# A change to a kernel

A Trainium2 kernel in Tile for eight cores. Each change is traced through the code before it is run; then its result is given, and at the end why.

## The inputs

From the reference program:

~~~python
D_MODEL = 1024
BATCH = 1
SEQ = 512
DEPTH = 2
GRID_W = 64
CTX_LEN = 256
Q_BLOCK = 128
ROPE_THETA = 10000.0
EPS = 1e-6
GQA_HEADS = 6
GQA_KV_HEADS = 2
GQA_HEAD_DIM = 64
GQA_WIDTH = GQA_HEADS * GQA_HEAD_DIM
DIFF_HEADS = 4
DIFF_QK_DIM = 32
DIFF_V_DIM = 64
DIFF_WIDTH = DIFF_HEADS * DIFF_V_DIM
MLA_HEADS = 6
MLA_NOPE = 64
MLA_ROPE = 32
MLA_V = 64
MLA_Q_RANK = 192
MLA_KV_RANK = 128
MLA_WIDTH = MLA_HEADS * MLA_V
MIX_WIDTH = GQA_WIDTH + DIFF_WIDTH + MLA_WIDTH
IN_SIZES = (
    GQA_HEADS * GQA_HEAD_DIM,
    GQA_KV_HEADS * GQA_HEAD_DIM,
    GQA_KV_HEADS * GQA_HEAD_DIM,
    2 * DIFF_HEADS * DIFF_QK_DIM,
    2 * DIFF_HEADS * DIFF_QK_DIM,
    DIFF_HEADS * DIFF_V_DIM,
    MLA_Q_RANK,
    MLA_KV_RANK,
    MLA_ROPE,
    GQA_WIDTH,
    DIFF_WIDTH,
    MLA_WIDTH,
)
IN_COLS = int(sum(IN_SIZES))
IN_SPLITS = tuple(int(s) for s in np.cumsum(IN_SIZES)[:-1])
DEEPNORM_ALPHA = (2.0 * DEPTH) ** 0.25
DEEPNORM_BETA = (8.0 * DEPTH) ** -0.25
def setup_float32(seed: int = 0) -> dict:
    key = jax.random.key(0)
    ks = jax.random.split(key, 21)
    def nrm(k, shape, s):
        return jax.random.normal(k, shape, jnp.float32) * s
    def gain(k, shape):
        return 1.0 + 0.02 * jax.random.normal(k, shape, jnp.float32)
    return {
        "x": nrm(ks[0], (BATCH, SEQ, D_MODEL), 1.0),
        "c": nrm(ks[1], (BATCH, D_MODEL), 1.0),
        "ctx": nrm(ks[2], (BATCH, CTX_LEN, D_MODEL), 1.0),
        "c_ctx": nrm(ks[3], (D_MODEL,), 1.0),
        "w_ada": nrm(ks[4], (DEPTH, D_MODEL, 3 * D_MODEL), 0.5 * D_MODEL ** -0.5),
        "b_ada": nrm(ks[5], (DEPTH, 3 * D_MODEL), 0.02),
        "w_in": nrm(ks[6], (DEPTH, D_MODEL, IN_COLS), D_MODEL ** -0.5),
        "gqa_q_g": gain(ks[7], (DEPTH, GQA_HEAD_DIM)),
        "gqa_k_g": gain(ks[8], (DEPTH, GQA_HEAD_DIM)),
        "diff_lq1": nrm(ks[9], (DEPTH, DIFF_QK_DIM), 0.1),
        "diff_lk1": nrm(ks[10], (DEPTH, DIFF_QK_DIM), 0.1),
        "diff_lq2": nrm(ks[11], (DEPTH, DIFF_QK_DIM), 0.1),
        "diff_lk2": nrm(ks[12], (DEPTH, DIFF_QK_DIM), 0.1),
        "diff_subln_g": gain(ks[13], (DEPTH, DIFF_V_DIM)),
        "mla_q_g": gain(ks[14], (DEPTH, MLA_Q_RANK)),
        "w_uq": nrm(ks[15], (DEPTH, MLA_Q_RANK, MLA_HEADS * (MLA_NOPE + MLA_ROPE)), MLA_Q_RANK ** -0.5),
        "mla_kv_g": gain(ks[16], (DEPTH, MLA_KV_RANK)),
        "w_ukv": nrm(ks[17], (DEPTH, MLA_KV_RANK, MLA_HEADS * (MLA_NOPE + MLA_V)), MLA_KV_RANK ** -0.5),
        "w_out": nrm(ks[18], (DEPTH, MIX_WIDTH, D_MODEL), DEEPNORM_BETA * MIX_WIDTH ** -0.5),
        "ln_g": gain(ks[19], (DEPTH, D_MODEL)),
        "ln_b": nrm(ks[20], (DEPTH, D_MODEL), 0.02),
    }
def setup_float32(seed=0):
    import zlib
    import numpy as np
    out = dict(_drawn_inputs(seed))
    spreads = {}
    factors = {'ctx': 6.198,
     'c_ctx': 3.474,
     'b_ada': 8.0,
     'gqa_q_g': 8.0,
     'gqa_k_g': 8.0,
     'diff_lq1': 8.0,
     'diff_lk1': 8.0,
     'diff_lq2': 8.0,
     'diff_lk2': 8.0,
     'diff_subln_g': 8.0,
     'mla_q_g': 8.0,
     'w_uq': 8.0,
     'mla_kv_g': 8.0,
     'w_ukv': 4.22}
    for name, (base, spread) in spreads.items():
        noise = np.random.default_rng([zlib.crc32(name.encode()), seed]).standard_normal(out[name].shape)
        drawn = base * np.exp(spread * noise) if base else spread * noise
        out[name] = __import__('jax').numpy.asarray(drawn.astype(out[name].dtype))
    for name, factor in factors.items():
        out[name] = (out[name] * factor).astype(out[name].dtype)
    return out
def setup_inputs():
    return {k: jnp.asarray(v).astype(jnp.bfloat16) for k, v in setup_float32(0).items()}
~~~

## The kernel

This version passes the check below. Parts that the changes do not touch are left out, as marked.

~~~python
import contextlib
import math
import numpy as np
import concourse.bass as bass
from concourse import mybir
F32 = mybir.dt.float32
BF = mybir.dt.bfloat16
FH = mybir.dt.float16
ALU = mybir.AluOpType
AF = mybir.ActivationFunctionType
AX = mybir.AxisListType
CORES = ("core_a", "core_b", "hbm")
# ... lines 13 to 15 left out
NT = 96
SRC = ((0, 64), (64, 96))
ET = mybir.EngineType
def input_shard_spec():
    return {
        "x": (None, CORES, None),
        "ctx": (None, CORES, None),
# ... lines 23 to 41 left out
def kernel(tc, ins, outs):
    nc = tc.nc
    V, A, G, T = nc.vector, nc.scalar, nc.gpsimd, nc.tensor
# ... lines 45 to 47 left out
    cp = es.enter_context(tc.tile_pool(name="cp", bufs=1))
    wp = es.enter_context(tc.tile_pool(name="wp", bufs=1))
    lp = es.enter_context(tc.tile_pool(name="lp", bufs=1))
    sp = es.enter_context(tc.tile_pool(name="sp", bufs=3))
    ps = es.enter_context(tc.psum_pool(name="ps", bufs=2))
    def psA(name, dt=F32):
        return ps.tile([128, 2, 512 if dt == F32 else 1024], dt, name=name, tag="A")
    def psT(name, dt=F32):
        return ps.tile([128, 512 if dt == F32 else 1024], dt, name=name, tag="T", bufs=1)
    def psH(name, dt=F32):
        return ps.tile([128, 512 if dt == F32 else 1024], dt, name=name, tag="H", bufs=1)
    def psO(name, dt=F32):
        return ps.tile([128, 512 if dt == F32 else 1024], dt, name=name, tag="O")
    def allgather(triples, stream):
        with tc.collective(replica_groups=groups, shared_outs=[t[0] for t in triples], sems=len(triples),
                           stream=stream) as cc:
            for sem, (dst, src, pat, sizes) in zip(cc.sems, triples):
                cc.remote_dma_broadcast_einops(dst, src, remote_sem=sem, repeat=pat, **({"sizes": sizes} if sizes else {}))
# ... lines 66 to 105 left out
    def load_g(i):
        dma(out=Wg[:], in_=win[i][:, :, 1760:2784])
# ... lines 108 to 113 left out
    def pace(after_ap, *tile_aps):
        for ap in tile_aps:
            G.tensor_copy(ap, after_ap)
# ... lines 117 to 120 left out
    dma(out=xb[64:96, :], in_=ins["ctx"][0])
# ... lines 122 to 128 left out
    G.memset(onesd[:], 1.0 / 256)
    ones1 = cp.tile([1, NT], BF, name="ones1")
    G.memset(ones1[:], 1.0)
    onet = cp.tile([128, 1], F32, name="onet")
    G.memset(onet[:], 1.0)
    epst = cp.tile([128, 1], F32, name="epst")
    G.memset(epst[:], EPS)
    QG = cp.tile([128, 6 * NT], FH, name="QG")
    V.memset(QG[:], 0.0)
# ... lines 138 to 156 left out
    def warm(n, bank=None):
        pw = (bank or psO)("pw")
        pw = pw[:, 0, :] if bank is psA else pw
        for _ in range(n):
            T.matmul(pw[:, 0:512], wrm[:, 0:128], wrm[:], start=True, stop=True)
    def split(src, hi, lo, eng=None):
        A.copy(hi, src)
        (eng or V).tensor_tensor(lo, src, hi, ALU.subtract)
    def rsqrt_act(out, in_, scale, p):
        A.activation(out, in_, AF.Ln, scale=scale, bias=epst[0:p, :])
        A.activation(out, out, AF.Exp, scale=-0.5)
    def sigmoid_act(out, in_, p):
        A.activation(out, in_, AF.Exp, scale=-1.0)
        A.activation(out, out, AF.Ln, bias=onet[0:p, :])
        A.activation(out, out, AF.Exp, scale=-1.0)
# ... lines 172 to 174 left out
    sigmoid_act(cf[:], pc[:, 0:16], 128)
    V.tensor_tensor(cf[:], cf[:], pc[:, 0:16], ALU.mult)
    csp = cp.tile([128, 2, 16], FH, name="csp")
    split(cf[:], csp[:, 0, :], csp[:, 1, :])
# ... lines 179 to 181 left out
    def mod_mm(i):
        hold0[i] = pm = psH(f"pm{i}")
        for t in range(3):
            o = pm[:, t * 4:t * 4 + 4]
            for k in range(8):
                T.matmul(o, wadas[i][:, k, t * 128:(t + 1) * 128], cview[:, k], start=(k == 0), stop=(k == 7))
    def mod_ev(i):
        pmv = hold0[i][:, 0:12].rearrange("p (t h s) -> p t h s", h=2, s=2)
        msum = cp.tile([128, 3, 2], F32, name=f"msum{i}")
        V.tensor_tensor(msum[:], pmv[:, :, 0, :], bada[:, i, :].unsqueeze(2).to_broadcast([128, 3, 2]), ALU.add)
        V.tensor_tensor(mmine[i][:], pmv[:, :, 1, :], msum[:], ALU.add)
# ... lines 193 to 205 left out
    def ln_finish(pst, n):
        mu2 = sp.tile([128, NT], F32, name="mu2", bufs=2)
        A.activation(mu2[:, 0:n], pst[:, 0:n], AF.Square, scale=0.25)
        mu = sp.tile([128, NT], F32, name="mu", bufs=2)
        A.mul(mu[:, 0:n], pst[:, 0:n], 0.25)
        va = sp.tile([128, NT], F32, name="va", bufs=2)
        V.scalar_tensor_tensor(va[:, 0:n], pst[:, n:2 * n], 4.0, mu2[:, 0:n], ALU.mult, ALU.subtract)
        V.tensor_scalar(va[:, 0:n], va[:, 0:n], 0.0, None, ALU.max)
        rs = sp.tile([128, NT], F32, name="rs", bufs=2)
        rsqrt_act(rs[:, 0:n], va[:, 0:n], 1.0, 128)
# ... lines 216 to 222 left out
    rsqrt_act(rs0[:], mv[:, 1:2], 1.0, NT)
    xh = lp.tile([NT, 1024], F32, name="xh", tag="U2")
    V.tensor_scalar(xh[:], xb[:], mv[:, 0:1], rs0[:], ALU.subtract, ALU.mult)
    warm(8)
    mod_mm(0)
# ... lines 228 to 231 left out
    mod_ev(0)
# ... lines 233 to 246 left out
    def make_tables(li, pcs):
# ... lines 248 to 260 left out
        A.copy(tb["kvg"][:], pcs[0:NT, a:b])
# ... lines 262 to 265 left out
    def make_tables2(li, pcl):
        lam_init = 0.8 - 0.6 * math.exp(-0.3 * li)
        tb["nlam"] = lp.tile([NT, 1], F32, name="nlam")
        lkv = sp.tile([NT, 64], F32, name="lkv", bufs=1)
        V.tensor_copy(lkv[:], pcl[0:NT, 64:128])
        lpr = sp.tile([NT, 2, 32], F32, name="lpr", bufs=1)
        V.tensor_tensor(lpr[:].rearrange("p a n -> p (a n)"), pcl[0:NT, 0:64], lkv[:], ALU.mult)
        ls = sp.tile([NT, 2], F32, name="ls")
        V.tensor_reduce(ls[:], lpr[:], AX.X, ALU.add)
        le = sp.tile([NT, 2], F32, name="le")
        A.activation(le[:], ls[:], AF.Exp)
        V.tensor_tensor(tb["nlam"][:], le[:, 1:2], le[:, 0:1], ALU.subtract)
# ... lines 278 to 282 left out
    def make_h(md, src, c0, c1, ctx_eng):
        sh, sc, _ = md
        n = c1 - c0
        for s, (ta, tb_) in enumerate(SRC):
# ... lines 287 to 289 left out
            e.tensor_tensor(o, src[:, :, ta:tb_], sc(c0, c1, s).unsqueeze(2).to_broadcast([128, n, w_]), ALU.mult)
            e.tensor_tensor(o, o, sh(c0, c1, s).unsqueeze(2).to_broadcast([128, n, w_]), ALU.add)
        A.copy(hh_[:, c0:c1, :], hf[:, c0:c1, :])
        G.tensor_tensor(hl_[:, c0:c1, :], hf[:, c0:c1, :], hh_[:, c0:c1, :], ALU.subtract)
    lnT = cp.tile([128, 32], F32, name="lnT")
    ax = cp.tile([128, 8, NT], F32, name="ax")
    def rope(dst, z, Ct, St, H, D, n):
        q = D // 4
        t1 = sp.tile([NT, 384], F32, name="rt1", bufs=2)
        t2 = sp.tile([NT, 384], F32, name="rt2", bufs=2)
# ... lines 300 to 307 left out
    def ssq(z, H, D, acc, n):
        junk = sp.tile([NT, 192], F32, name="junk", bufs=2)
        for h in range(H):
            A.activation(junk[0:n, 0:D], z[:, h * D:(h + 1) * D], AF.Square, accum_out=acc[:, h:h + 1])
    uqn = cp.tile([128, 2, 384], BF, name="uqn")
    wuk = cp.tile([128, 384], BF, name="wuk")
    hold = {}
    def weight_prep():
        G.tensor_copy(uqn[:].rearrange("p c (h d) -> p c h d", d=64),
                      wuq[:].rearrange("p c (h d) -> p c h d", d=96)[:, :, :, 0:64])
        pwk = psH("pwk", BF)
# ... lines 319 to 322 left out
        hold["pwk"] = pwk
    def weight_ev():
        A.copy(wuk[:], hold["pwk"][:, 0:384])
    for li in range(2):
        L1 = li == 0
        nq = NT if L1 else 64
# ... lines 329 to 331 left out
        if L1:
            pct, pct2 = tables_mm(0, psT("pcs")), tables_mm2(0, psH("pcl"))
            warm(4)
# ... lines 335 to 356 left out
        mqs = lp.tile([NT, 2, 192], FH, name="mqs")
        kss = sp.tile([NT, 4], F32, name="kss")
        krs = sp.tile([NT, 4], F32, name="krs")
        mKA = lp.tile([128, 5 * NT], FH, name="mKA")
        mKP = lp.tile([96, NT], FH, name="mKP")
        KA = lp.tile([128, 8, 3 * NT], FH, name="KA")
        KM = lp.tile([128, 8, 2 * NT], FH, name="KM")
        Vt = lp.tile([128, 6, 384], FH, name="Vt")
        Vm = lp.tile([128, 6, nv], FH, name=f"Vm{li}", tag="Vm")
        QS3 = lp.tile([NT, 256], FH, name="QS3")
        zqs = lp.tile([NT, 384], F32, name="zqs")
        ukvv = wukv[:].rearrange("p (h d) -> p h d", d=128)
        mq_t = [(c, (mqTa, mqTb)[c][:, j * nq:(j + 1) * nq]) for c in range(2) for j in range(2)]
        ssq(z1[:, 0:128], 2, 64, kss[:, 0:2], NT)
        rsqrt_act(krs[:, 0:2], kss[:, 0:2], 1.0 / 64, NT)
        rope(gk[:], z1[:, 0:128], tb["gCk"][:], tb["gSk"][:], 2, 64, NT)
        rope(KS[:, 1:3, :].rearrange("p a d -> p (a d)"), z2[:, 0:256], C32, S32, 8, 32, NT)
        V.tensor_tensor(KS[:, 0, :].rearrange("p (h d) -> p h d", d=64), gk[:].rearrange("p (h d) -> p h d", d=64),
                        krs[:, 0:2].unsqueeze(2).to_broadcast([NT, 2, 64]), ALU.mult)
        A.copy(mineA[:, 0:128], z1[:, 128:256])
        A.copy(mineA[:, 128:384], z2[:, 256:512])
        ptA = psT("ptA", FH)
        for s in (1, 2, 0):
            T.transpose(ptA[:, s * NT:(s + 1) * NT], KS[:, s, :], identh[0:NT, 0:NT])
        A.copy(mKA[:, 0:3 * NT], ptA[:, 0:3 * NT])
        allgather([(KA[:], mKA[:, 0:3 * NT], "R p f -> S p R f", None),
                   (Vt[:], mineA[:], "R (k t) c -> S (R t) k c", {"k": 6})], f"ka{li}")
        zq = psH("pzq")[0:nq, :]
        for k in range(8):
            T.matmul(zq[:, 0:384], hh_[:, k, 0:nq], Wq[:, k, 0:384], start=(k == 0), stop=(k == 7))
        rope(QS3[0:nq], zr[:, 0:256], C32s, S32s, 8, 32, nq)
        ssq(z3[:, 0:192], 1, 192, kss[:, 3:4], NT)
        ssq(z3[:, 192:320], 1, 128, kss[:, 2:3], NT)
        for a, b, w in ((2, 3, 128), (3, 4, 192)):
            A.activation(krs[:, a:b], kss[:, a:b], AF.Ln, scale=1.0 / w, bias=epst[0:NT, :])
        A.activation(krs[:, 2:4], krs[:, 2:4], AF.Exp, scale=-0.5)
        pt3 = psT("pt3", FH)
        for s in range(2):
            T.transpose(pt3[:, s * nq:(s + 1) * nq], QS3[0:nq, s * 128:(s + 1) * 128], identh[0:nq, 0:nq])
        warm(5, psA)
        p3v = pt3[:, 0:2 * nq].rearrange("p (s t) -> p s t", t=nq)
        rope(kpe[:], z3[:, 320:352], C32, S32, 1, 32, NT)
        for i in range(4):
            r = slice(32 * i, 32 * i + 32)
            V.tensor_copy(QD[r, 0:512].rearrange("p (s i t) -> p s i t", s=2, i=4)[:, :, i], p3v[r, :, 0:64])
        V.scalar_tensor_tensor(mqn[0:nq], z3[0:nq, 0:192], krs[0:nq, 3:4], tb["mqg"][0:nq], ALU.mult, ALU.mult)
        split(mqn[0:nq], mqs[0:nq, 0, :], mqs[0:nq, 1, :])
        A.copy(zqs[0:nq], zq[:, 0:384])
        V.scalar_tensor_tensor(kvn[:], z3[:, 192:320], krs[:, 2:3], tb["kvg"][:], ALU.mult, ALU.mult)
        split(kvn[:], KS[:, 3, :], KS[:, 4, :])
        split(kpe[:], KP[:, 0:32], KP[:, 32:64])
        G.tensor_copy(KP[:, 64:96], kpe[:])
        G.tensor_copy(mineB[:], KS[:, 3:5, :].rearrange("p a d -> p (a d)")[:, 0:nv])
        if L1:
            for i in range(4):
                r = slice(32 * i, 32 * i + 32)
                A.copy(QD[r, 512:768].rearrange("p (s i t) -> p s i t", s=2, i=4)[:, :, i], p3v[r, :, 64:96])
        def q0_pe():
            hold["pt4"] = pt4 = psT("pt4", FH)
            for j in range(2):
                T.transpose(pt4[:, j * nq:(j + 1) * nq], mqs[0:nq, j, 0:128], identh[0:nq, 0:nq])
            for j in range(2):
                T.transpose(pt4[0:64, (2 + j) * nq:(3 + j) * nq], mqs[0:nq, j, 128:192], identh[0:nq, 0:nq])
        def q0_ev():
            pt4 = hold["pt4"]
            V.tensor_copy(mqTa[:, 0:2 * nq], pt4[:, 0:2 * nq])
            V.tensor_copy(mqTb[0:64, 0:2 * nq], pt4[0:64, 2 * nq:4 * nq])
        def kb_pe():
            hold["ptB"] = ptB = psT("ptB", FH)
# ... lines 426 to 432 stand in the diff
            allgather([(KM[:], mKA[:, 3 * NT:5 * NT], "R p f -> S p R f", None),
                       (KPE[0:96], mKP[:], "R p f -> S p R f", None),
                       (Vm[:], mineB[:], "R (k t) c -> S (R t) k c", {"k": 6})], f"km{li}")
            if L1:
                pace(Vm[0:1, 0, 0:1], Wg[0:1, 0, 0:1])
                load_g(0)
                wadas[1] = load_wada(1)
                load_o(0)
        KAv = KA[:].rearrange("p r (s t) -> p r s t", t=NT)
        KMv = KM[:].rearrange("p r (s t) -> p r s t", t=NT)
        gq = lp.tile([NT, 384], F32, name="gq")
        gqt = lp.tile([NT, 384], F32, name="gqt")
        gqs = lp.tile([NT, 384], F32, name="gqs")
        qrs = sp.tile([NT, 6], F32, name="qrs")
        def gqa_pre():
            n = nq
            z = zqs[0:n]
            G.tensor_tensor(gqs[0:n], z, z, ALU.mult)
            g3 = gq[0:n].rearrange("p (h d) -> p h d", d=64)
            G.tensor_tensor(g3, z.rearrange("p (h d) -> p h d", d=64), tb["gCq"][0:n].unsqueeze(1).to_broadcast([n, 6, 64]), ALU.mult)
            t2v = gqt[0:n].rearrange("p (h f a q) -> p a h f q", h=6, f=2, a=2)
            zv = z.rearrange("p (h f a q) -> p a h f q", h=6, f=2, a=2)
            Sv = tb["gSq"][0:n].rearrange("p (f a q) -> p a f q", f=2, a=2)
            for ab in range(2):
                G.tensor_tensor(t2v[:, ab], zv[:, 1 - ab], Sv[:, ab].unsqueeze(1).to_broadcast([n, 6, 2, 16]), ALU.mult)
            G.tensor_tensor(gq[0:n], gq[0:n], gqt[0:n], ALU.add)
# ... lines 459 to 480 stand in the diff
        qnl = lp.tile([128, 3 * NT], FH, name="qnl")
        QAh = lp.tile([128, 6 * NT], FH, name="QAh")
        QAl = lp.tile([128, 6 * NT], FH, name="QAl")
        def mla_a_pe():
            uqv = wuq[:].rearrange("p c (h d) -> p c h d", d=96)
            hold["ppe"] = ppe = psO("ppe")
            hold["pnt"] = pnt = psO("pnt")
            for j in range(3):
                for n_, (c, l) in enumerate(mq_t):
# ... lines 490 to 497 stand in the diff
                for j in range(3):
# ... lines 499 to 520 stand in the diff
                A.copy(QP[0:96, 384:576].rearrange("p (h t) -> p h t", t=32), p5v[:, :, 64:96])
        GT = lp.tile([128, 2, 3 * NT], F32, name="GT")
        GB = lp.tile([NT, 256], F32, name="GB")
        def gate_T(j):
            pg = psH(f"pg{j}")
            for jj in range(3):
                c0 = jj * 128 + (640 if j else 0)
                o = pg[:, jj * nq:(jj + 1) * nq]
                hs = (hh_, hl_) if (L1 and j) else (hh_,)
                for k in range(8):
                    for n_, h in enumerate(hs):
# ... lines 532 to 551 stand in the diff
        def residual_prep():
            if L1:
                ptx = psH("ptx", BF)
                for k in range(8):
                    T.transpose(ptx[:, k * NT:(k + 1) * NT], xb[:, k * 128:(k + 1) * 128], identb[0:NT, 0:NT])
                hold["ptx"] = ptx
        def residual_ev():
            if L1:
                A.mul(ax[:], hold["ptx"][:, 0:8 * NT].rearrange("p (k t) -> p k t", t=NT), ALPHA)
        def lnT_pe():
            hold["pln"] = pln = psH("pln", BF)
            T.transpose(pln[:, 0:32], lnr[:], identb[0:32, 0:32])
        def lnT_ev():
            A.copy(lnT[:], hold["pln"][:, 0:32])
        def next_mods():
            if L1:
                malls[1] = mod_gather(1)
                pace(malls[1][0:1, 0, 0:1], Wkv[0:1, 0, 0:1], Wkv[0:1, 0, 256:257])
                load_kv(1, 0, 8)
                load_q(1)
        hhT = lp.tile([128, 8, NT], FH, name="hhT")
        hlT = lp.tile([128, 3, NT], FH, name="hlT")
        def keyord(kv, k0, k1):
            return kv.rearrange("p r (k t) -> p k r t", t=16)[:, k0:k1]
        def stage1(t):
            n, ctx = t["n"], t["ctx"]
            S = psA("S")
            if not ctx:
                for c in range(2):
                    ps_ = t["passes"]
                    for n_, (l, kv) in enumerate(ps_):
                        T.matmul(S[0:n, c, 0:384], l, keyord(kv, 3 * c, 3 * c + 3), start=(n_ == 0), stop=(n_ == len(ps_) - 1))
                Sv, nk, ax = S[0:n, :, 0:384], 768, AX.XY
            else:
                ps_ = t["passes"]
                for n_, (l, kv) in enumerate(ps_):
                    T.matmul(S[0:n, 0, 0:256], l, keyord(kv, 4, 6), start=(n_ == 0), stop=(n_ == len(ps_) - 1))
                Sv, nk, ax = S[0:n, 0, 0:256], 256, AX.X
            t["S"], t["nk"], t["ax"] = Sv, nk, ax
        def stage1m(t):
            n, Sv, nk, ax = t["n"], t["S"], t["nk"], t["ax"]
            mx = sp.tile([128, 1], F32, name="mx", bufs=4)
            V.tensor_reduce(mx[0:n], Sv, ax, ALU.max, negate=True)
            t["mx"] = mx
        def stage1e(t):
            n, Sv, nk, mx = t["n"], t["S"], t["nk"], t["mx"]
            P = sp.tile([128, 768], FH, name="P", bufs=3)
            l = sp.tile([128, 1], F32, name="l", bufs=4)
            Pd = P[0:n, 0:nk]
            if nk == 768:
                Pd = Pd.rearrange("p (a k) -> p a k", a=2)
            A.activation(Pd, Sv, AF.Exp, bias=mx[0:n], accum_out=l[0:n])
            t["P"], t["l"] = P, l
        def stage1b(t):
            n, P, l, nk = t["n"], t["P"], t["l"], t["nk"]
            nb = nk // 128
            t["nb"] = nb
            if "rl" in t:
                w = 32 if t["ctx"] else 64
                for a, o in enumerate(t["rl"]):
                    V.reciprocal(o, l[a * w:(a + 1) * w])
                t["Pn"] = P[0:n, 0:nk].rearrange("p (k f) -> p k f", f=128)
                return
            rl = sp.tile([128, 1], F32, name="rl", bufs=4)
            V.reciprocal(rl[0:n], l[0:n])
            Pn = sp.tile([128, 768], FH, name="Pn", bufs=3)
            V.tensor_scalar(Pn[0:n, 0:nk], P[0:n, 0:nk], rl[0:n], None, ALU.mult)
            t["Pn"] = Pn[0:n, 0:nk].rearrange("p (k f) -> p k f", f=128)
        def stage2(t):
            n, nb, Pn = t["n"], t["nb"], t["Pn"]
            pt = psT("ppt", FH)
            for kt in range(nb):
                T.transpose(pt[:, kt * n:(kt + 1) * n], Pn[:, kt], identh[0:n, 0:n])
            t["pt"] = pt
        def stage2e(t):
            n, nb, pt = t["n"], t["nb"], t["pt"]
            PT = sp.tile([128, 768], FH, name="PT", bufs=3)
            (V.tensor_copy if t["dve"] else A.copy)(PT[:, 0:nb * n], pt[:, 0:nb * n])
            t["PT"] = PT[:, 0:nb * n].rearrange("p (k q) -> p k q", q=n)
        def stage3(t):
            t["pv"](t["PT"], 4 if t["ctx"] else 0)
            if t.get("post"):
                t["post"]()
        def qcols(h0, nh, ctx):
            return (slice(None), slice(384 + h0 * 32, 384 + (h0 + nh) * 32) if ctx else slice(h0 * 64, (h0 + nh) * 64))
        acc = {}
        def gqa_tile(h0, nh, ctx):
            w = 32 if ctx else 64
            t0 = 64 if ctx else 0
            def pv(PT, k0):
                if "og" not in acc:
                    acc["og"] = psO("og")
                ogv = acc["og"][:, 0:3 * nq].rearrange("p (c t) -> p c t", t=nq)
                for a in range(nh):
                    h = h0 + a
                    b, g = (h % 2) * 64, h // 3
                    o = ogv[b:b + 64, h // 2, t0:t0 + w]
                    for kt in range(k0, 6):
                        T.matmul(o, Vt[:, kt, g * 64:g * 64 + 64], PT[:, kt - k0, a * w:(a + 1) * w],
                                 start=(kt == k0), stop=(kt == 5))
            return dict(n=nh * w, ctx=ctx, passes=[(QG[qcols(h0, nh, ctx)], KAv[:, :, 0, :])], pv=pv)
        def gqa_post():
            og = acc["og"]
            V.tensor_tensor(hhT[:, 0:3, 0:nq], og[:, 0:3 * nq].rearrange("p (c t) -> p c t", t=nq),
                            GT[:, 0, 0:3 * nq].rearrange("p (c t) -> p c t", t=nq), ALU.mult)
        RL = lp.tile([NT, 2, 4], F32, name="RL")
        def diff_tile(j, ctx):
            w = 32 if ctx else 64
            t0 = 64 if ctx else 0
            if ctx:
                lhs, slot, hs = QD[:, 512 + j * 128:640 + j * 128], 1 + j, range(4 * j, 4 * j + 4)
            else:
                lhs, slot, hs = QD[:, j * 128:(j + 1) * 128], 1 + j // 2, range(2 * j, 2 * j + 2)
            def pv(PT, k0):
                if "od" not in acc:
                    acc["od"] = psO("od")
                for a, hh in enumerate(hs):
                    hd, s = hh // 2, hh % 2
                    o = acc["od"][t0:t0 + w, s * 256 + hd * 64:s * 256 + hd * 64 + 64]
                    for kt in range(k0, 6):
                        T.matmul(o, PT[:, kt - k0, a * w:(a + 1) * w], Vt[:, kt, 128 + hd * 64:192 + hd * 64],
                                 start=(kt == k0), stop=(kt == 5))
            return dict(n=128, ctx=ctx, passes=[(lhs, KAv[:, :, slot, :])], pv=pv,
                        rl=[RL[t0:t0 + w, hh % 2, hh // 2:hh // 2 + 1] for hh in hs])
        def diff_post():
            od = acc["od"]
            V.tensor_scalar(RL[0:nq, 1, :], RL[0:nq, 1, :], tb["nlam"][0:nq], None, ALU.mult)
            dd = lp.tile([NT, 2, 256], F32, name="dd")
            V.tensor_tensor(dd[0:nq].rearrange("p s (h d) -> p s h d", d=64), od[0:nq, 0:512].rearrange("p (s h d) -> p s h d", s=2, d=64),
                            RL[0:nq].unsqueeze(3).to_broadcast([nq, 2, 4, 64]), ALU.mult)
            do = lp.tile([NT, 256], F32, name="do")
            G.tensor_tensor(do[0:nq], dd[0:nq, 0, :], dd[0:nq, 1, :], ALU.add)
            dq2 = lp.tile([NT, 256], F32, name="dq2")
            G.tensor_tensor(dq2[0:nq], do[0:nq], do[0:nq], ALU.mult)
            acc["do"], acc["dq2"] = do, dq2
# ... lines 687 to 701 stand in the diff
            pt6 = psH("pt6", FH)
# ... lines 703 to 709 stand in the diff
        OLl = lp.tile([128, 6, NT], FH, name="OLl")
        nhl = 2 if L1 else 1
        def mla_tile(h0, nh, ctx):
            w = 32 if ctx else 64
            t0 = 64 if ctx else 0
            c = qcols(h0, nh, ctx)
            def pv(PT, k0):
                key = "olc" if ctx else "oll"
                if key not in acc:
                    acc[key] = psO(key)
                o = acc[key][:, h0 * w:(h0 + nh) * w]
                for kt in range(k0, 6):
                    for hl in range(nhl):
                        T.matmul(o, Vm[:, kt, hl * 128:128 + hl * 128], PT[:, kt - k0, :],
                                 start=(kt == k0 and hl == 0), stop=(kt == 5 and hl == nhl - 1))
            return dict(n=nh * w, ctx=ctx, pv=pv,
                        passes=[(QAh[c], KMv[:, :, 0, :]), (QAh[c], KMv[:, :, 1, :]), (QAl[c], KMv[:, :, 0, :]),
                                (QP[c], KPE[:])])
        def mla_evac(ctx):
            w = 32 if ctx else 64
            t0 = 64 if ctx else 0
            v = acc["olc" if ctx else "oll"][:, 0:6 * w].rearrange("p (h t) -> p h t", t=w)
            if L1:
                split(v, OLh[:, :, t0:t0 + w], OLl[:, :, t0:t0 + w])
            else:
                A.copy(OLh[:, :, t0:t0 + w], v)
        def mla_fin():
            hold["om"] = om = psO("om")
            qs = (OLh, OLl)[0:nhl]
            for h in (0, 2, 4, 1, 3, 5):
                b = (h % 2) * 64
                o = om[b:b + 64, (h // 2) * nq:(h // 2 + 1) * nq]
                for n_, q in enumerate(qs):
                    T.matmul(o, ukvv[:, h, 64:128], q[:, h // 2 + 3 * (h % 2), 0:nq], start=(n_ == 0), stop=(n_ == nhl - 1))
        def mla_fin_ev():
            omv = hold["om"][:, 0:3 * nq].rearrange("p (c t) -> p c t", t=nq)
            gv = GT[:, 1, 0:3 * nq].rearrange("p (c t) -> p c t", t=nq)
            if L1:
                tm = lp.tile([128, 3, NT], F32, name="tm")
                V.tensor_tensor(tm[:], omv, gv, ALU.mult)
                split(tm[:], hhT[:, 5:8, :], hlT[:])
            else:
                V.tensor_tensor(hhT[:, 5:8, 0:nq], omv, gv, ALU.mult)
        dl = [diff_tile(j, False) for j in range(4)]
        ml = [mla_tile(h0, 2, False) for h0 in (0, 2, 4)]
        gl = [gqa_tile(h0, 2, False) for h0 in (0, 2, 4)]
        dc = [diff_tile(j, True) for j in range(2)] if L1 else []
        mc = [mla_tile(0, 4, True), mla_tile(4, 2, True)] if L1 else []
        gc_ = [gqa_tile(0, 4, True), gqa_tile(4, 2, True)] if L1 else []
        if L1:
            tiles = dl[0:3] + dc[0:1] + dl[3:4] + dc[1:2] + ml[0:2] + mc[0:1] + ml[2:3] + mc[1:2]
            tiles += gl[0:1] + gc_[0:1] + gl[1:2] + gc_[1:2] + gl[2:3]
        else:
            tiles = dl + ml + gl
        (dl + dc)[-1]["post"] = diff_post
        ml[-1]["post"] = lambda: mla_evac(False)
        if L1:
            mc[-1]["post"] = lambda: mla_evac(True)
        gl[-1]["post"] = gqa_post
        def tabs_pe():
            hold["pct"] = tables_mm(1, psH("pcs"))
        def tabs_ev():
            make_tables(1, hold["pct"])
        def tabs_pe2():
            hold["pct2"] = tables_mm2(1, psH("pcl"))
# ... lines 775 to 820 stand in the diff
        pst = psT("pst")
        def resid(c, py):
            for s, (ta, tb) in enumerate(SRC[0:2 if L1 else 1]):
                V.scalar_tensor_tensor(U[:, c, ta:tb], py[:, ta:tb], gt(c, s),
                                       ax[:, c, ta:tb], ALU.mult, ALU.add)
            A.activation(Uh[:, c, 1, 0:nq], U[:, c, 0:nq], AF.Square, scale=0.25)
            G.tensor_copy(Uh[:, c, 0, 0:nq], U[:, c, 0:nq])
        for c in range(8):
            py = psO("py")
            o = py[:, 0:nq]
            terms = [(k, hhT[:, k, 0:nq]) for k in range(8)] + ([(k, hlT[:, k - 5, :]) for k in range(5, 8)] if L1 else [])
            for n_, (k, h) in enumerate(terms):
                T.matmul(o, wo[:, k, c * 128:(c + 1) * 128], h, start=(n_ == 0), stop=(n_ == len(terms) - 1))
            resid(c, py)
            if c >= 2:
                ln_mm(pst, c - 2, nq)
        for c in (6, 7):
            ln_mm(pst, c, nq)
        if L1:
            load_ukv(1)
            load_o(1)
        mu, rs = ln_finish(pst, nq)
        def bc(ap, n):
            return ap.unsqueeze(1).to_broadcast([128, n, nq])
        if L1:
            pst2 = psH("pst2")
            x1 = lp.tile([128, 8, NT], F32, name="x1", tag="U2")
            for c in range(0, 8, 2):
                n2 = nrm[:, c:c + 2, :]
                V.tensor_tensor(n2, U[:, c:c + 2, :], bc(mu, 2), ALU.subtract)
                V.tensor_tensor(n2, n2, bc(rs, 2), ALU.mult)
            for c in range(0, 8, 2):
                for k in (c, c + 1):
                    A.activation(x1[:, k, :], nrm[:, k, :], AF.Identity, scale=lng(k), bias=lnb(k))
                G.tensor_copy(Uh[:, c:c + 2, 0, :], x1[:, c:c + 2, :])
                V.scalar_tensor_tensor(Uh[:, c:c + 2, 1, :], x1[:, c:c + 2, :], 0.0625, x1[:, c:c + 2, :], ALU.mult, ALU.mult)
            for k in range(8):
                ln_mm(pst2, k, NT)
            warm(7)
            mu, rs = ln_finish(pst2, NT)
            for a, b in ((0, 2), (2, 5), (5, 8)):
                n2 = nrm[:, a:b, :]
                V.tensor_tensor(n2, x1[:, a:b, :], bc(mu, b - a), ALU.subtract)
                V.tensor_tensor(n2, n2, bc(rs, b - a), ALU.mult)
                make_h(mods[1], n2, a, b, G)
            G.tensor_scalar(ax[:, :, 0:64], x1[:, :, 0:64], ALPHA, None, ALU.mult)
        else:
            xo = lp.tile([128, 8, 64], BF, name="xo")
            pto = psT("pto", BF)
            ob = lp.tile([64, 1024], BF, name="ob")
            oall = wp.tile([64, 8, 1024], BF, name="oall", tag="Wg")
            for c in (0, 4):
                n3 = nrm[:, c:c + 4, 0:64]
                V.tensor_tensor(n3, U[:, c:c + 4, 0:64], bc(mu, 4), ALU.subtract)
                V.tensor_tensor(n3, n3, bc(rs, 4), ALU.mult)
                if c == 0:
                    for k in range(4):
                        A.activation(xo[:, k, :], nrm[:, k, 0:64], AF.Identity, scale=lng(k), bias=lnb(k))
                else:
                    gb_, bb_ = (lnT[:, li * 8 + o + c:li * 8 + o + c + 4].unsqueeze(2).to_broadcast([128, 4, 64]) for o in (0, 16))
                    V.tensor_tensor(n3, n3, gb_, ALU.mult)
                    V.tensor_tensor(xo[:, c:c + 4, :], n3, bb_, ALU.add)
                for k in range(c, c + 4):
                    T.transpose(pto[0:64, k * 128:(k + 1) * 128], xo[:, k, :], identb[:])
                hs = slice(c * 128, c * 128 + 512)
                (V.tensor_copy if c else A.copy)(ob[:, hs], pto[0:64, hs])
            halves = [slice(0, 512), slice(512, 1024)]
            allgather([(oall[:, :, hs], ob[:, hs], "R p f -> S p R f", None) for hs in halves], "o")
            for hs in halves:
                nc.sync.dma_start(out=outs[0][0].rearrange("(r p) f -> p r f", p=64)[:, :, hs], in_=oall[:, :, hs])
    es.close()
~~~

## The check

Each version is built for the chip and then run in the instruction-level simulator with its race detector on. The run must end, and the outputs must be finite and agree with the reference within bounds. A version can fail by a data race, a semaphore race, a deadlock, NaN or inf, wrong values, a read of memory that it has not written, or a refusal by the build. The simulator fills memory that was never written with NaN and refuses most reads of bytes that still belong to an earlier tile. Tile gives a tile its slot at its first write; tiles of one tag take their slots in the order in which the code first writes them, while other ready work may be reordered; a deadlock over slots is found when the kernel is built. The race detector takes semaphore waits and drains, with what follows from them, as order. Queue order serves between TensorE's matmuls and transposes, except in the row-tile case below; on another engine it does not order a compute instruction's write after an earlier compute instruction's read, whatever the distance. It also counts as data races, when nothing orders them, two engines on one PSUM bank and 32-partition quadrant, reads included; two matmuls from different row tiles of one tiling mode into one bank and quadrant; and two Pool instructions in which different Q7 cores both read or both write the same 16 partitions, the cores being counted from each operand's start partition. A wait on an engine's compute instruction covers its earlier compute instructions. Most reads of SBUF or PSUM bytes last written under another tensor's name are refused, padding included.

## Change 1, to the kernel above

~~~diff
--- before.py
+++ after.py
@@ -426,7 +426,7 @@
             for s in range(2):
                 T.transpose(ptB[:, s * NT:(s + 1) * NT], KS[:, 3 + s, :], identh[0:NT, 0:NT])
             T.transpose(ptB[0:96, 2 * NT:3 * NT], KP[:], identh[0:NT, 0:NT])
-        def kb_ev():
+        def kb_A():
             ptB = hold["ptB"]
             A.copy(mKA[:, 3 * NT:5 * NT], ptB[:, 0:2 * NT])
             A.copy(mKP[:], ptB[0:96, 2 * NT:3 * NT])
@@ -459,22 +459,24 @@
         def gqa_pre2():
             qss = sp.tile([NT, 6], F32, name="qss")
             V.tensor_reduce(qss[0:nq], gqs[0:nq].rearrange("p (h d) -> p h d", d=64), AX.X, ALU.add)
-            rsqrt_act(qrs[0:nq], qss[0:nq], 1.0 / 64, nq)
+            hold["qss"] = qss
+        def gqa_rs_A():
+            rsqrt_act(qrs[0:nq], hold["qss"][0:nq], 1.0 / 64, nq)
         QS1 = lp.tile([NT, 3, 2, 64], FH, name="QS1")
-        def gqa_a_ev():
-            V.tensor_tensor(QS1[0:nq].rearrange("p j a d -> p a j d"), gq[0:nq].rearrange("p (a j d) -> p a j d", a=2, d=64),
+        def gqa_a():
+            G.tensor_tensor(QS1[0:nq].rearrange("p j a d -> p a j d"), gq[0:nq].rearrange("p (a j d) -> p a j d", a=2, d=64),
                             qrs[0:nq].rearrange("p (a j) -> p a j", a=2).unsqueeze(3).to_broadcast([nq, 2, 3, 64]), ALU.mult)
         def gqa_b_pe():
             hold["pt1"] = pt1 = psH("pt1", FH)
             for j in range(3):
                 T.transpose(pt1[:, j * nq:(j + 1) * nq], QS1[0:nq, j].rearrange("p a d -> p (a d)"), identh[0:nq, 0:nq])
-        def gqa_b_ev():
+        def gqa_b_V():
             p1v = hold["pt1"][:, 0:3 * nq].rearrange("p (j t) -> p j t", t=nq)
             for a in range(2):
                 r = slice(64 * a, 64 * a + 64)
-                (A.copy if a else V.tensor_copy)(QG[r, a * 192:a * 192 + 192].rearrange("p (j t) -> p j t", t=64), p1v[r, :, 0:64])
+                V.tensor_copy(QG[r, a * 192:a * 192 + 192].rearrange("p (j t) -> p j t", t=64), p1v[r, :, 0:64])
                 if L1:
-                    (A.copy if a else V.tensor_copy)(
+                    V.tensor_copy(
                         QG[r, 384 + a * 96:384 + a * 96 + 96].rearrange("p (j t) -> p j t", t=32), p1v[r, :, 64:96])
         QS4 = lp.tile([NT, 6, 96], FH, name="QS4")
         qnh = lp.tile([128, 3 * NT], FH, name="qnh")
@@ -490,8 +492,10 @@
                     T.matmul(pnt[:, j * nq:(j + 1) * nq], uqn[:, c, j * 128:(j + 1) * 128], l, start=(n_ == 0), stop=(n_ == 3))
             for n_, (c, l) in enumerate(mq_t):
                 T.matmul(ppe[0:nq, 0:192], l, uqv[:, c, :, 64:96], start=(n_ == 0), stop=(n_ == 3))
-        def mla_a_ev():
-            split(hold["pnt"][:, 0:3 * nq], qnh[:, 0:3 * nq], qnl[:, 0:3 * nq])
+        def mla_a_A():
+            A.copy(qnh[:, 0:3 * nq], hold["pnt"][:, 0:3 * nq])
+        def mla_a_V():
+            V.tensor_tensor(qnl[:, 0:3 * nq], hold["pnt"][:, 0:3 * nq], qnh[:, 0:3 * nq], ALU.subtract)
         def mla_b_pe():
             hold["pq"] = pq = [psH("pqa0"), psO("pqa1")]
             for b in range(2):
@@ -499,22 +503,30 @@
                     for n_, q in enumerate((qnh, qnl)):
                         T.matmul(pq[b][:, j * nq:(j + 1) * nq], wuk[b * 64:b * 64 + 64, j * 128:(j + 1) * 128],
                                  q[b * 64:b * 64 + 64, j * nq:(j + 1) * nq], start=(n_ == 0), stop=(n_ == 1))
-        def mla_b_ev(a):
+        def mla_b_parts(a):
             v = hold["pq"][a][:, 0:3 * nq].rearrange("p (h t) -> p h t", t=nq)
-            split(v[:, :, 0:64], *(q[:, a * 192:a * 192 + 192].rearrange("p (j t) -> p j t", t=64) for q in (QAh, QAl)))
+            yield v[:, :, 0:64], *(q[:, a * 192:a * 192 + 192].rearrange("p (j t) -> p j t", t=64) for q in (QAh, QAl))
             if L1:
-                split(v[:, :, 64:96], *(q[:, 384 + a * 96:384 + a * 96 + 96].rearrange("p (j t) -> p j t", t=32) for q in (QAh, QAl)))
+                yield v[:, :, 64:96], *(q[:, 384 + a * 96:384 + a * 96 + 96].rearrange("p (j t) -> p j t", t=32) for q in (QAh, QAl))
+        def mla_b_A(a):
+            for src, hi, lo in mla_b_parts(a):
+                A.copy(hi, src)
+        def mla_b_V(a):
+            for src, hi, lo in mla_b_parts(a):
+                V.tensor_tensor(lo, src, hi, ALU.subtract)
         def mla_c_ev():
             qpe = lp.tile([NT, 192], F32, name="qpe")
             rope(qpe[0:nq], hold["ppe"][0:nq, 0:192], C32, S32, 6, 32, nq)
-            split(qpe[0:nq].rearrange("p (h d) -> p h d", d=32), QS4[0:nq, :, 0:32], QS4[0:nq, :, 64:96])
+            q3 = qpe[0:nq].rearrange("p (h d) -> p h d", d=32)
+            V.tensor_copy(QS4[0:nq, :, 0:32], q3)
+            G.tensor_tensor(QS4[0:nq, :, 64:96], q3, QS4[0:nq, :, 0:32], ALU.subtract)
             G.tensor_copy(QS4[0:nq, :, 32:64], QS4[0:nq, :, 0:32])
         def mla_d_pe():
             hold["pt5"] = pt5 = psH("pt5", FH)
             for h in range(6):
                 p = h // 2 + 3 * (h % 2)
                 T.transpose(pt5[0:96, p * nq:(p + 1) * nq], QS4[0:nq, h, :], identh[0:nq, 0:nq])
-        def mla_d_ev():
+        def mla_d_A():
             p5v = hold["pt5"][0:96, 0:6 * nq].rearrange("p (h t) -> p h t", t=nq)
             A.copy(QP[0:96, 0:384].rearrange("p (h t) -> p h t", t=64), p5v[:, :, 0:64])
             if L1:
@@ -532,20 +544,23 @@
                         T.matmul(o, Wg[:, k, c0:c0 + 128], h[:, k, 0:nq], start=(k == 0 and n_ == 0),
                                  stop=(k == 7 and n_ == len(hs) - 1))
             hold[f"pg{j}"] = pg
-        def gate_T_ev(j):
+        def gate_T_A(j):
             pg = hold[f"pg{j}"]
-            gte = sp.tile([128, 3 * NT], F32, name="gte", bufs=2)
+            hold["gte", j] = gte = sp.tile([128, 3 * NT], F32, name="gte", bufs=2)
             sigmoid_act(gte[:, 0:3 * nq], pg[:, 0:3 * nq], 128)
+        def gate_T_V(j):
+            pg, gte = hold[f"pg{j}"], hold["gte", j]
             V.tensor_tensor(GT[:, j, 0:3 * nq], gte[:, 0:3 * nq], pg[:, 0:3 * nq], ALU.mult)
         def gate_B():
             pgb = psH("pgb")
             for k in range(8):
                 T.matmul(pgb[0:nq, 0:256], hh_[:, k, 0:nq], Wg[:, k, 384:640], start=(k == 0), stop=(k == 7))
             hold["pgb"] = pgb
-        def gate_B_ev():
-            pgb = hold["pgb"]
-            gbe = lp.tile([NT, 256], F32, name="gbe")
-            sigmoid_act(gbe[0:nq], pgb[0:nq, 0:256], nq)
+        def gate_B_A():
+            hold["gbe"] = gbe = lp.tile([NT, 256], F32, name="gbe")
+            sigmoid_act(gbe[0:nq], hold["pgb"][0:nq, 0:256], nq)
+        def gate_B_V():
+            pgb, gbe = hold["pgb"], hold["gbe"]
             V.tensor_tensor(GB[0:nq], gbe[0:nq], pgb[0:nq, 0:256], ALU.mult)
             GB3 = GB[0:nq].rearrange("p (h d) -> p h d", d=64)
             G.tensor_tensor(GB3, GB3, tb["sub_g"][0:nq].unsqueeze(1).to_broadcast([nq, 4, 64]), ALU.mult)
@@ -687,15 +702,16 @@
         def diff_norm():
             dss = sp.tile([NT, 4], F32, name="dss")
             V.tensor_reduce(dss[0:nq], acc["dq2"][0:nq].rearrange("p (h d) -> p h d", d=64), AX.X, ALU.add)
-            drs = sp.tile([NT, 4], F32, name="drs")
-            rsqrt_act(drs[0:nq], dss[0:nq], 1.0 / 64, nq)
-            acc["drs"] = drs
+            acc["dss"] = dss
             do = acc["do"]
             G.tensor_tensor(do[0:nq], do[0:nq], GB[0:nq], ALU.mult)
+        def diff_rs_A():
+            acc["drs"] = drs = sp.tile([NT, 4], F32, name="drs")
+            rsqrt_act(drs[0:nq], acc["dss"][0:nq], 1.0 / 64, nq)
         def diff_gate():
             do, drs = acc["do"], acc["drs"]
             dsp = lp.tile([NT, 256], FH, name="dsp")
-            V.tensor_tensor(dsp[0:nq].rearrange("p (h d) -> p h d", d=64), do[0:nq].rearrange("p (h d) -> p h d", d=64),
+            G.tensor_tensor(dsp[0:nq].rearrange("p (h d) -> p h d", d=64), do[0:nq].rearrange("p (h d) -> p h d", d=64),
                             drs[0:nq].unsqueeze(2).to_broadcast([nq, 4, 64]), ALU.mult)
             acc["dsp"] = dsp
         def diff_fin():
@@ -703,7 +719,7 @@
             for c in range(2):
                 T.transpose(pt6[:, c * nq:(c + 1) * nq], acc["dsp"][0:nq, c * 128:(c + 1) * 128], identh[0:nq, 0:nq])
             hold["pt6"] = pt6
-        def diff_fin_ev():
+        def diff_fin_A():
             pt6 = hold["pt6"]
             A.copy(hhT[:, 3:5, 0:nq], pt6[:, 0:2 * nq].rearrange("p (c t) -> p c t", t=nq))
         OLh = lp.tile([128, 6, NT], FH, name="OLh")
@@ -775,46 +791,50 @@
         def tabs_ev2():
             make_tables2(1, hold["pct2"])
             mods[1] = mod_views(1, malls[1])
-        def b_ev(a):
-            return lambda: mla_b_ev(a)
+        def on(f, *a):
+            return lambda: f(*a)
         if L1:
-            pe = {0: [q0_pe, weight_prep, gqa_pre], 1: [mla_a_pe, kb_pe], 2: [mla_b_pe], 4: [mla_d_pe], 5: [gqa_b_pe], 6: [residual_prep], 7: [lnT_pe],
-                  8: [lambda: mod_mm(1)], 9: [gate_B], 10: [lambda: gate_T(1)], 11: [lambda: gate_T(0)], 12: [tabs_pe],
-                  13: [tabs_pe2], 14: [diff_fin, mla_fin]}
-            ev = {1: [q0_ev, weight_ev], 2: [mla_a_ev, kb_ev], 3: [b_ev(0), mla_c_ev], 4: [b_ev(1), gqa_pre2], 5: [mla_d_ev, gqa_a_ev], 6: [gqa_b_ev],
-                  7: [residual_ev], 8: [lnT_ev], 9: [lambda: mod_ev(1), next_mods], 10: [gate_B_ev], 11: [lambda: gate_T_ev(1), diff_norm],
-                  12: [lambda: gate_T_ev(0), lambda: load_g(1)], 13: [tabs_ev, diff_gate], 14: [tabs_ev2], 15: [diff_fin_ev, mla_fin_ev]}
+            mid = {0: [q0_pe], 14: [diff_fin]}
+            pe = {0: [weight_prep, mla_a_pe, gqa_pre], 1: [mla_b_pe, kb_pe], 3: [mla_d_pe], 4: [residual_prep], 5: [lnT_pe],
+                  6: [gqa_b_pe], 7: [on(mod_mm, 1)], 8: [gate_B], 9: [on(gate_T, 1)], 10: [on(gate_T, 0)], 11: [tabs_pe], 12: [tabs_pe2],
+                  14: [mla_fin]}
+            evA = {1: [mla_a_A, weight_ev], 2: [on(mla_b_A, 0), on(mla_b_A, 1), kb_A], 4: [mla_d_A, gqa_rs_A], 5: [residual_ev],
+                   6: [lnT_ev], 9: [gate_B_A], 10: [on(gate_T_A, 1)], 11: [on(gate_T_A, 0), diff_rs_A], 15: [diff_fin_A]}
+            evV = {0: [q0_ev], 1: [mla_a_V, mla_c_ev], 2: [on(mla_b_V, 0)], 3: [on(mla_b_V, 1), gqa_pre2], 4: [gqa_a], 7: [gqa_b_V],
+                   8: [on(mod_ev, 1), next_mods], 9: [gate_B_V], 10: [on(gate_T_V, 1), diff_norm],
+                   11: [on(gate_T_V, 0), diff_gate, on(load_g, 1)], 12: [tabs_ev], 13: [tabs_ev2], 15: [mla_fin_ev]}
         else:
-            pe = {-1: [q0_pe, weight_prep], 0: [mla_a_pe, gqa_pre, kb_pe], 1: [mla_b_pe], 2: [mla_d_pe], 3: [gate_B], 4: [gqa_b_pe], 5: [lambda: gate_T(1)],
-                  6: [lambda: gate_T(0)], 9: [diff_fin], 10: [mla_fin]}
-            ev = {0: [q0_ev, weight_ev], 1: [mla_a_ev, kb_ev], 2: [b_ev(0), mla_c_ev], 3: [b_ev(1), mla_d_ev, gqa_pre2], 4: [gate_B_ev, gqa_a_ev], 5: [gqa_b_ev],
-                  6: [lambda: gate_T_ev(1)], 7: [lambda: gate_T_ev(0)], 8: [diff_norm],
-                  9: [diff_gate], 10: [diff_fin_ev], 11: [mla_fin_ev]}
+            mid = {-1: [q0_pe], 9: [diff_fin]}
+            pe = {0: [weight_prep, mla_a_pe, gqa_pre, kb_pe], 1: [mla_b_pe], 2: [mla_d_pe], 3: [gate_B], 4: [gqa_b_pe],
+                  5: [on(gate_T, 1)], 6: [on(gate_T, 0)], 10: [mla_fin]}
+            evA = {0: [], 1: [mla_a_A, weight_ev, kb_A], 2: [on(mla_b_A, 0), on(mla_b_A, 1)], 3: [mla_d_A, gqa_rs_A],
+                   4: [gate_B_A], 6: [on(gate_T_A, 1)], 7: [on(gate_T_A, 0)], 8: [diff_rs_A], 10: [diff_fin_A]}
+            evV = {0: [q0_ev], 1: [mla_a_V, mla_c_ev], 2: [on(mla_b_V, 0), on(mla_b_V, 1), gqa_pre2], 3: [gqa_a], 4: [gate_B_V], 5: [gqa_b_V],
+                   6: [on(gate_T_V, 1)], 7: [on(gate_T_V, 0), diff_norm], 8: [diff_gate], 11: [mla_fin_ev]}
         for i, t in enumerate(tiles):
             t["dve"] = i % 2 == 1
         nt_ = len(tiles)
-        for f in pe.get(-1, []):
-            f()
+        def run(d, i):
+            for f in d.get(i, []):
+                f()
+        run(mid, -1)
         for i in range(nt_ + 3):
             if i < nt_:
                 stage1(tiles[i])
-            if i < nt_:
                 stage1m(tiles[i])
-            for f in ev.get(i, []):
-                f()
+            run(mid, i)
+            run(evA, i)
             if 0 <= i - 2 < nt_:
                 stage2(tiles[i - 2])
                 stage2e(tiles[i - 2])
+            if 0 <= i - 1 < nt_:
+                stage1b(tiles[i - 1])
+            run(evV, i)
             if i < nt_:
                 stage1e(tiles[i])
-            if 0 <= i - 1 < nt_:
-                stage1b(tiles[i - 1])
             if 0 <= i - 3 < nt_:
                 stage3(tiles[i - 3])
-            if i < 7:
-                warm(2 if tiles[i]["ctx"] else 1, psH)
-            for f in pe.get(i, []):
-                f()
+            run(pe, i)
         gt = md[2]
         lng = lambda k: lnT[:, li * 8 + k:li * 8 + k + 1]
         lnb = lambda k: lnT[:, li * 8 + 16 + k:li * 8 + 17 + k]
~~~

### Trace

1. Hunks in order.
- `kb_ev` becomes `kb_A`; body and all-gather unchanged.
- `gqa_pre2` keeps the reduce and stores `hold["qss"]`; `gqa_rs_A` runs the rsqrt into `qrs`. `gqa_a` writes `QS1` on Pool instead of Vector. `gqa_b_V` evacuates `pt1` (tag H) on Vector only.
- `mla_a_ev` splits into `mla_a_A` (`qnh`) and `mla_a_V` (`qnl`), both reading `pnt` (tag O). `mla_b_ev` becomes the generator `mla_b_parts` with an A and a V half over `pqa0` (H) and `pqa1` (O).
- `mla_c_ev` copies the high part on Vector and subtracts on Pool. `mla_d_ev` is renamed.
- Gates split into A and V halves with `hold["gte", j]` and `hold["gbe"]`.
- `diff_norm` stores `acc["dss"]`; `diff_rs_A` makes `drs`; `diff_gate` moves to Pool.
- The schedule becomes `mid`, `pe`, `evA`, `evV`. `stage1b` and `evV` precede `stage1e`; the loop's `warm` on H is gone.

2. Tag T (one bank), layer 0. At i=0, `q0_pe` first-writes `pt4` and `q0_ev` reads it in `evV[0]`. At i=1, `pe` runs `kb_pe`, writing `ptB`. At i=2, `evA` runs `kb_A` before `stage2(tiles[0])` writes `ppt`. Then each `stage2` is followed at once by `stage2e`. In layer 1, `pt4` is at -1, `q0_ev` at 0, `ptB` in `pe[0]`, `kb_A` in `evA[1]`, first `ppt` at i=2. Every reader is issued before the next first write, so T has no cycle.

3. Tag H (one bank), layer 0. Does any tile lose the bank before its reader is issued?
- `pwk` pe0, read evA1; `pqa0` pe1, read evA2 and evV2; `pt5` pe3, read evA4; `ptx` pe4, read evA5; `pln` pe5, read evA6; `pt1` pe6, read evV7.
- `pm1` pe7, read evV8; `pgb` pe8, read evA9 and evV9; `pg1` pe9, read evA10 and evV10; `pg0` pe10, read evA11 and evV11.
- `pcs` pe11, read evV12; `pcl` pe12, read evV13; `pt6` mid14, read evA15.

All alternate. Layer 1: `pwk` 0/1, `pqa0` 1/2, `pt5` 2/3, `pgb` 3/4, `pt1` 4/5, `pg1` 5/6, `pg0` 6/7, `pt6` 9/10. The removed warm tiles had no reader, so nothing waited on their data.

4. Tag O (two banks), layer 0, 16 tiles. `ppe` bank 0 and `pnt` bank 1 are written in pe0. `pqa1` needs `ppe` finished: `mla_c_ev` is in evV1, before `mla_b_pe` in pe1. `od` at i=3 (`stage3` of tile 0) takes `pnt`'s bank, read last at evV1. `oll` starts with tile 6 at i=9, in the bank of `pqa1`, read last at evV3. `olc` starts with tile 8 at i=11, after `diff_post` read `od` at i=8. `og` starts with tile 11 at i=14; `oll` was evacuated at i=12. `om` follows in pe14, after `stage3` of that trip; `olc` was evacuated at i=13.

Layer 1, 10 tiles: `od` i=3, post at i=6; `oll` i=7, evacuated at i=9; `og` i=10; `om` pe10. The first-write order and the releases agree.

5. Reads of moved values. Does `mla_a_pe`, now in pe0, read unwritten `mqTa` or `uqn`? `q0_ev` is in evV0 and `weight_prep` stands ahead of it in the same list. `mla_b_pe` in pe1 needs `wuk` (evA1), `qnh` (evA1) and `qnl` (evV1); all are there. `mla_d_pe` reads `QS4`, whose three 32-wide parts `mla_c_ev` writes at evV1. Layer 1 has the same order one trip or less apart. No unwritten operand arises.

6. `qss` is made at evV3 (layer 1: 2), `qrs` at evA4 (3), `QS1` at evV4 (3), `pt1` at pe6 (4), `QG` at evV7 (5). The first GQA `stage1` is tile 11 at i=11, or tile 7 at i=7. MLA's first `stage1` is tile 6 at i=6, or tile 4 at i=4; `QAh` and `QAl` end at evV3 (2) and `QP` at evA4 (3). The margin in layer 1 is one trip, and it suffices.

7. Diff chain: `diff_post` at i=8 creates `do` and `dq2`; `diff_norm` evV10, with `GB` from evV9; `diff_rs_A` evA11; `diff_gate` evV11; `diff_fin` mid14. Layer 1: post at i=6, then evV7, evA8, evV8, mid9; `GB` evV4. `GT` halves are written at evV10/11 (6/7), before `gqa_post` and `mla_fin_ev`. Each key exists when read.

8. Tables: `make_tables(1)` runs at i=12 and replaces `tb`. Layer 0's last users are `nlam` at i=8 and `sub_g` at evV9; the sine tables are used by i=1. `load_g(1)` at evV11 is after all three gate matmul groups were issued, so Tile sees the write after the reads. `next_mods` at evV8 precedes `mod_views` at 13. The internals of `make_tables` are partly left out.

9. Two engines in one bank: `mla_b_A` may copy the context columns of `pqa0` while `mla_b_V` reads its latent columns. The Trainium skill's PSUM page counts even read against read as a collision. The operands are slices of one PSUM tile, and Tile orders any same-bank pair of two engines within a tensor. The old split had that pairing too; the gate and `pnt` halves are additionally tied by `gte` and `qnh`. Ordered.

10. Legality. The skill's GPSIMD page bars Pool from PSUM: `gq`, `qrs`, `QS1`, `q3`, `QS4`, `do`, `drs`, `dsp` are all SBUF. `gqa_a` has three free dimensions, 2, 3 and 64, with step 0 on the last of one input. All these Pool operands start at partition 0, so core k keeps partitions 16k onward in consecutive instructions such as `QS4` subtract then copy, or `do` then `dsp`. On Vector, `qnl` and `QAl` each take one PSUM and one SBUF input. `gqa_b_V` with a=1 reads and writes from partition 64. `qss`, `dss` keep fp32.

11. Does the reordered pipeline overrun a rotating buffer? P has three slots; `stage1e(i)` takes that of P(i-3), whose last read, `stage2`, was in trip i-1. `stage1b(i-1)` still follows `stage1e(i-1)`. `l` and `mx` have four; `gte` has two for two uses. No overrun.

12. Python: `yield v[...], *(...)` gives three values for `src, hi, lo`; `on(f, *a)` binds its arguments at once, so no late index slips in. Values differ only by the engine doing the same fp16 rounding.

13. Forecast: no fault was reached. The riskiest new access is the A and V halves reading one `pq` bank after being separated; Tile's same-bank ordering closes it, with `QAh` feeding the subtract. Slot order on H and O is the next risk, and the counts of steps 3 and 4 alternate. The version should pass.

Verdict before the run: it passes the check (chance of passing: 88 in 100).

### Result

The version passed the check.

## Why change 1 passed

A near version read memory that it had not written, or went out of bounds:

~~~text
concourse.bass_interp.WorkerFailure: Worker process crashed during simulation: 1 (exit code 1), 4 (exit code 1), 6 (exit code 1), 7 (exit code 1), 8 (exit code 1)
Worker 1 raised RuntimeError: Attempt to read data for sbuf tensor uqn_269 (id: 52) accessed memory that's uninitialized
(The other workers' errors are in this exception's `raised`, and on stderr.)
~~~

From that version to this one:

~~~diff
--- before.py
+++ after.py
@@ -796,5 +796,5 @@
         if L1:
             mid = {0: [q0_pe], 14: [diff_fin]}
-            pe = {0: [mla_a_pe, weight_prep, gqa_pre], 1: [mla_b_pe, kb_pe], 3: [mla_d_pe], 4: [residual_prep], 5: [lnT_pe],
+            pe = {0: [weight_prep, mla_a_pe, gqa_pre], 1: [mla_b_pe, kb_pe], 3: [mla_d_pe], 4: [residual_prep], 5: [lnT_pe],
                   6: [gqa_b_pe], 7: [on(mod_mm, 1)], 8: [gate_B], 9: [on(gate_T, 1)], 10: [on(gate_T, 0)], 11: [tabs_pe], 12: [tabs_pe2],
                   14: [mla_fin]}
@@ -806,5 +806,5 @@
         else:
             mid = {-1: [q0_pe], 9: [diff_fin]}
-            pe = {0: [mla_a_pe, weight_prep, gqa_pre, kb_pe], 1: [mla_b_pe], 2: [mla_d_pe], 3: [gate_B], 4: [gqa_b_pe],
+            pe = {0: [weight_prep, mla_a_pe, gqa_pre, kb_pe], 1: [mla_b_pe], 2: [mla_d_pe], 3: [gate_B], 4: [gqa_b_pe],
                   5: [on(gate_T, 1)], 6: [on(gate_T, 0)], 10: [mla_fin]}
             evA = {0: [], 1: [mla_a_A, weight_ev, kb_A], 2: [on(mla_b_A, 0), on(mla_b_A, 1)], 3: [mla_d_A, gqa_rs_A],
~~~

`uqn` is one `cp` tile. Its only printed writer is `G.tensor_copy(uqn[:]...` in `weight_prep`; its only printed reader is `mla_a_pe`, through `uqn[:, c, j * 128:(j + 1) * 128]`.

The kernel before change 1 kept the two in different trips: `weight_prep` in `pe[0]` and `mla_a_pe` in `pe[1]` for layer 0, -1 and 0 for layer 1. Change 1 puts both in `pe[0]`, so the order inside the list decides. `run` calls the functions in list order, and Tile derives a read's dependency from writes already traced. `pe = {0: [weight_prep, mla_a_pe, gqa_pre]` makes the matmul wait for the copy.

The near version listed `mla_a_pe` first. No write had been traced, so nothing was waited for, and the message names `uqn_269` as uninitialized. That rule comes from the code and the message. Hunk 1 accounts for the message: layer 0 is the tile's first use. With hunk 2's near order alone, layer 1 would likely read layer 0's finite weights, giving wrong values (not run).

Slots hold as well: on tags T, H and O each reader is issued before the next first write of its bank.

On a chip. No chip run of this version is shown, and a pass in the simulator leaves that open.

The trace in hindsight. The forecast was right. Step 5 decided it: it asks about `uqn` and closes on `weight_prep` standing ahead in the same list, the very order the near version reversed.

Step 11 is false in "whose last read, `stage2`, was in trip i-1". That is so only for diff tiles, where `t["Pn"]` is `P` itself. For MLA and GQA tiles `stage2` reads the copy `Pn`, and the last read of P(i-3) is `stage1b` in trip i-2. The slot is free either way.

Step 4 has the first two O tiles the wrong way round. A tile gets its slot at its first write, and `mla_a_pe` runs its `pnt` matmuls before its `ppe` matmuls, although `psO("ppe")` is called first. In first-write order `pqa1` therefore follows `pnt`, and `od` follows `ppe`. Both are last read in `evV[1]`, ahead of `mla_b_pe`, so the conclusion of that step stands.

The pass settles the same-bank pairing of step 9 for the simulator, and it settles that the slots of steps 2 to 4 do not deadlock. Step 8 leaves the internals of `make_tables` partly unseen.

To carry over. When a reschedule moves the writer of a tile and its reader into the same list, check that the writer stands first; for a tile reused across layers, check each layer's list, since a late write there would leave the earlier layer's finite data to be read.
